# A change to a kernel

A Trainium2 kernel in raw Bass. Each change is traced through the code before it is run; then its result is given, and at the end why.

## The inputs

From the reference program:

~~~python
D_MODEL = 1024
BATCH = 1
SEQ = 512
DEPTH = 2
HEAD_DIM = 128
N_Q_HEADS = D_MODEL // HEAD_DIM
N_KV_HEADS = N_Q_HEADS // 4
W_ATT = N_Q_HEADS * HEAD_DIM
W_KV = N_KV_HEADS * HEAD_DIM
W_SC = D_MODEL
SC_WIDTH = 3
W_CF = D_MODEL
CF_WIDTH = 31
GRID_W = 64
Q_BLOCK = 128
ROPE_THETA = 10000.0
RMS_EPS = 1e-6
LN_EPS = 1e-5
SPLITS = (W_SC, W_SC, W_SC, W_SC,
          W_ATT, W_KV, W_KV, W_ATT,
          W_CF, W_CF, W_CF,
          D_MODEL, D_MODEL, D_MODEL)
P_IN = sum(SPLITS)
kernel_name = "hybrid_conv_gqa_conformer_encoder"
_drawn_inputs = setup_inputs
def setup_inputs(seed: int = 0) -> dict:
    key = jax.random.key(seed)
    ks = jax.random.split(key, 16)
    f32 = jnp.float32
    L, D = DEPTH, D_MODEL
    def nrm(k, shape, scale):
        return jax.random.normal(k, shape, f32) * scale
    return {
        "x": nrm(ks[0], (BATCH, SEQ, D), 1.0),
        "norm_pre": 1.0 + nrm(ks[1], (L, D), 0.05),
        "norm_post": 1.0 + nrm(ks[2], (L, D), 0.05),
        "w_in": nrm(ks[3], (L, D, P_IN), D ** -0.5),
        "conv_a_w": nrm(ks[4], (L, SC_WIDTH, W_SC), SC_WIDTH ** -0.5),
        "q_norm": 1.0 + nrm(ks[5], (L, HEAD_DIM), 0.05),
        "k_norm": 1.0 + nrm(ks[6], (L, HEAD_DIM), 0.05),
        "conv_c_w": nrm(ks[7], (L, CF_WIDTH, W_CF), CF_WIDTH ** -0.5),
        "conv_c_b": nrm(ks[8], (L, W_CF), 0.02),
        "ln_c_g": 1.0 + nrm(ks[9], (L, W_CF), 0.05),
        "ln_c_b": nrm(ks[10], (L, W_CF), 0.02),
        "w_out_a": nrm(ks[11], (L, W_SC, D), W_SC ** -0.5),
        "w_out_b": nrm(ks[12], (L, W_ATT, D), W_ATT ** -0.5),
        "w_out_c": nrm(ks[13], (L, W_CF, D), W_CF ** -0.5),
        "w_o": nrm(ks[14], (L, D, D), D ** -0.5),
    }
def setup_inputs(seed=0):
    import zlib
    import numpy as np
    out = dict(_drawn_inputs(seed))
    spreads = {}
    factors = {'q_norm': 8.0, 'k_norm': 8.0, 'ln_c_b': 4.606}
    for name, (base, spread) in spreads.items():
        noise = np.random.default_rng([zlib.crc32(name.encode()), seed]).standard_normal(out[name].shape)
        drawn = base * np.exp(spread * noise) if base else spread * noise
        out[name] = __import__('jax').numpy.asarray(drawn.astype(out[name].dtype))
    for name, factor in factors.items():
        out[name] = (out[name] * factor).astype(out[name].dtype)
    return out
~~~

## The kernel

This version passes the check below. Parts that the changes do not touch are left out, as marked.

~~~python
from contextlib import ExitStack
import numpy as np
import concourse.bass as bass
from concourse import mybir
from concourse.alu_op_type import AluOpType as ALU
F32 = mybir.dt.float32
F32R = mybir.dt.float32r
ACT = mybir.ActivationFunctionType
AX_X = mybir.AxisListType.X
P = 128
D = 1024
SEQ = 512
DEPTH = 2
KC = D // P
TB = SEQ // P
HEADS = KC
KV_HEADS = 2
GROUP = HEADS // KV_HEADS
TAPS_A, TAPS_C = 3, 31
PAD_A, PAD_C = TAPS_A // 2, TAPS_C // 2
RMS_EPS, LN_EPS = 1e-6, 1e-5
# ... lines 22 to 26 left out
UNIT_TILES = ("q", "a_c", "a_x", "a_b", "a_g", "b_g", "c_v", "c_u")
UT = len(UNIT_TILES)
GROUP_SLABS = 2 + GROUP * UT
GROUP_USES = TB + GROUP * UT
SLAB_A = KV_HEADS * GROUP_SLABS
USE_A = KV_HEADS * GROUP_USES
SLAB_B, USE_B = SLAB_A + 2 * KC, USE_A + 2 * KC
# ... lines 34 to 42 stand in the diff
PC_BIAS = PC_C + (KC + 1) * TAPS_C
PC_A = PC_BIAS + KC + 1
PC_LNG = PC_A + KC * TAPS_A
# ... lines 46 to 55 left out
    for gate, out in (("m_a", "w_out_a"), ("m_b", "w_out_b")):
# ... lines 57 to 64 left out
def encoder_kernel(nc, x, slabs, params, pre_gain, post_gain, ident, rot, cos, sin, residual, out):
    with ExitStack() as ctx:
        def sb(name, shape, dt=F32, where=ctx):
            return where.enter_context(nc.sbuf_tensor(name, shape, dt))
        def sem(name):
            return ctx.enter_context(nc.semaphore(name))
# ... lines 71 to 78 stand in the diff
        xres = cc[:, 1:KC + 1, :].rearrange("p (t a) n -> p t (a n)", t=TB)
        raw = sb("raw", [P, 2, KC, P])
        w_hi, w_lo = sb("w_hi", [P, 2, KC, P], F32R), sb("w_lo", [P, 2, KC, P], F32R)
        with ExitStack() as attention_time:
            k_hi, k_lo = (sb(n, [P, SEQ], F32R, attention_time) for n in ("k_hi", "k_lo"))
# ... lines 84 to 91 stand in the diff
        first_hi, first_lo = (a[:].rearrange("p a (b n) -> p (a b) n", n=P) for a in (pt_hi, pt_lo))
# ... lines 93 to 106 stand in the diff
        ca = sb("ca", [P, 2, SEQ])
        val = sb("val", [P, SEQ])
        bval = sb("bval", [P, SEQ])
# ... lines 110 to 113 left out
        ones = sb("ones", [P, 1])
        ln_eps = sb("ln_eps", [P, 1])
        half_neg = sb("half_neg", [P, TB])
# ... lines 117 to 123 stand in the diff
        const_ld, ident_ld, rot_ld, saved, store = sem("const_ld"), sem("ident_ld"), sem("rot_ld"), sem("saved"), sem("store")
        xr_ld = [sem(f"xr_ld{t}") for t in range(TB)]
        pre_ld, post_ld = sem("pre_ld"), sem("post_ld")
        slab_ld = [sem(f"slab_ld{i}") for i in range(2)]
        hi_ready, lo_ready = sem("hi_ready"), sem("lo_ready")
        mm_done = sem("mm_done")
        taken = [sem(f"taken{i}") for i in range(BANKS)]
        setup = sem("setup")
        rot_ready, par_ld, taps_ready = sem("rot_ready"), sem("par_ld"), sem("taps_ready")
        x_ready, x_sq, x_ms, x_r, xn_ready, x_tr, h_hi_ready, h_lo_ready = (
            sem(n) for n in ("x_ready", "x_sq", "x_ms", "x_r", "xn_ready", "x_tr", "h_hi_ready", "h_lo_ready"))
# ... lines 135 to 140 left out
        pt_tr, pt_hi_ready, pt_lo_ready, pv_done = (sem(n) for n in ("pt_tr", "pt_hi_ready", "pt_lo_ready", "pv_done"))
        b_tanh, b_val, b_hi, b_lo = (sem(n) for n in ("b_tanh", "b_val", "b_hi", "b_lo"))
        a_conv, a_tanh, a_val, a_hi, a_lo = (
            sem(n) for n in ("a_conv", "a_tanh", "a_val", "a_hi", "a_lo"))
        c_step, c_ready, c_summed = sem("c_step"), sem("c_ready"), sem("c_summed")
        m_tanh, m_val, y_ready, y_hi, y_lo = (sem(n) for n in ("m_tanh", "m_val", "y_ready", "y_hi", "y_lo"))
        ln_mean, ln_xc, ln_sq, ln_sum, ln_var, ln_sd, ln_r = (
# ... lines 148 to 154 stand in the diff
            return turns + b // BANKS + 2
# ... lines 156 to 165 stand in the diff
            pool.memset(mean_w[:], 1.0 / D).then_inc(setup, 1)
            pool.memset(half_neg[:], -0.5).then_inc(setup, 1)
            pool.memset(ln_eps[:], LN_EPS).then_inc(setup, 1)
            pool.memset(upad[:], 0.0).then_inc(setup, 1)
            pool.memset(axpad[:], 0.0).then_inc(setup, 1)
            pool.memset(rs[:, 0:1], 0.0).then_inc(lo_ready, 2)
            pool.memset(rs[:, 1:2], 0.0).then_inc(mm_done, 2)
# ... lines 173 to 177 left out
            pool.tensor_copy(rot_r[:], rot_f).then_inc(rot_ready, 1)
            def lo(base, s, hi_part=None, to=None):
                if to is None:
                    hi_part, to = w_hi[:, s % 2], w_lo[:, s % 2]
                pool.wait_ge(hi_ready, base + s + 1)
                pool.tensor_tensor(to, raw[:, s % 2], hi_part.bitcast(F32), ALU.subtract)\
                    .then_inc(lo_ready, 1)
# ... lines 185 to 197 stand in the diff
                    with pool.Fori(0, GROUP) as i:
# ... lines 199 to 216 stand in the diff
                act.dma_start(xres[:, t, :], x[t * P:(t + 1) * P, :]).then_inc(xr_ld[t], 16)
                if t == 0:
                    act.dma_start(rot_f, rot).then_inc(rot_ld, 16)
                    act.dma_start(gpre[:], pre_gain[0].broadcast_to((P, D))).then_inc(pre_ld, 16)
                    act.dma_start(ident_sb[:], ident).then_inc(ident_ld, 16)
# ... lines 222 to 263 stand in the diff
                        turns = l * LAYER_TURNS + g * (GROUP_USES // BANKS) + i * (UT // BANKS) + 1
                        u = l * HEADS + g * GROUP + i
                        j = g * GROUP + i
                        rope = kg * (GROUP + 1) + i + 1
                        def exps(t):
                            act.wait_ge(s_nb, u * TB + t + 1)
                            act.activation(probs[:, t, :], ps_s[:], ACT.Exp, bias=nb[:, t:t + 1],
                                           scale=srq[:, t:t + 1], accum_out=rs[:, t:t + 1]).then_inc(s_exp, 1)
# ... lines 272 to 292 left out
                        hi(base, 5, use)
                        exps(2)
                        exps(3)
# ... lines 296 to 302 stand in the diff
                        act.wait_ge(a_val, u + 1)
                        act.activation(p1_hi[:, j, :], val[:], ACT.Copy, scale=0.5).then_inc(a_hi, 1)
                        pt_part(2)
                        hi(base, 8, use)
# ... lines 307 to 320 stand in the diff
                        for s in range(2):
                            hi(base, 2 * s + 2, use)
                            act.wait_ge(taken[(2 * s + 3) % BANKS], taken_at(turns, 2 * s - 1))
                            act.activation(gate[:], bank[2 * s][:], ACT.Tanh, scale=0.5).then_inc(taken[2 * s], 1)
                            if squares:
                                act.wait_ge(ln_xc, l * KC + jj * 2 + s + 1)
                                act.wait_ge(ln_sum, l * (KC + 1) + jj * 2 + 1)
                                act.activation(sq[:, s, :], cc[:, jj * 2 + s + 1, :], ACT.Square).then_inc(ln_sq, 1)
                            hi(base, 2 * s + 3, use)
# ... lines 330 to 335 left out
                base = l * LAYER_SLABS + SLAB_G
                use = l * LAYER_USES + USE_G + 2
                for c in range(KC):
# ... lines 339 to 344 left out
                    if c:
                        act.wait_ge(taken[(c - 1) % BANKS], taken_at(l * LAYER_TURNS + USE_G // BANKS, c - 1))
                    act.activation(gate[:], bank[c % BANKS][:], ACT.Tanh, scale=0.5).then_inc(g_t, 1)
                    act.wait_ge(n_v, n + 1)
                    act.activation(p1_hi[:, c, :], bval[:], ACT.Copy, scale=0.25).then_inc(n_hi, 1)
# ... lines 350 to 373 stand in the diff
            pe.wait_ge(ident_ld, 16)
            def product(out, k, hi_a, lo_a, hi_b, lo_b, first, last):
                pe.matmul(out, hi_a, hi_b, start=first, stop=False)
                pe.matmul(out, hi_a, lo_b, start=False, stop=False)
                return pe.matmul(out, lo_a, hi_b, start=False, stop=last)
            def half_tile(slab, s, turns, b, act_hi, act_lo, part, ready=None, slab_hi=None, slab_lo=None):
# ... lines 380 to 387 left out
                for k in range(part * KC // 2, (part + 1) * KC // 2):
                    mm = product(out, k, slab_hi[:, k, :], slab_lo[:, k, :], act_hi[:, k, :], act_lo[:, k, :],
                                 k == 0, k == KC - 1)
                if part == 1:
                    mm.then_inc(mm_done, 1)
# ... lines 393 to 423 stand in the diff
                        pe.matmul(ps_t[:], rot_r[:], g_hi[:], start=True, stop=False)
                        pe.matmul(ps_t[:], rot_r[:], g_lo[:], start=False, stop=True).then_inc(rot_done, 1)
                    def unit(i, first):
                        base = l * LAYER_SLABS + g * GROUP_SLABS + i * UT + 2
                        turns = l * LAYER_TURNS + g * (GROUP_USES // BANKS) + i * (UT // BANKS) + 1
# ... lines 429 to 435 stand in the diff
                            ts = slice(t * P, (t + 1) * P)
                            if t == 0:
                                pe.wait_ge(q_ms, u + 1)
                            else:
                                pe.wait_ge(s_exp, u * TB + t)
                            product(ps_s[:], 0, r_hi[:, ts], r_lo[:, ts], k_hi[:], k_lo[:], True, True).then_inc(s_done, 1)
                        def turn(b):
# ... lines 443 to 446 left out
                            for t in range(TB):
                                mm = pe.transpose(ps_t[:, t * P:(t + 1) * P], probs[:, t, b * P:(b + 1) * P], ident_sb[:])
# ... lines 449 to 455 left out
                        if first:
                            pe.wait_ge(k_norm, kg + 1)
                            for t in range(TB):
                                mm = pe.transpose(ps_t[:, t * P:(t + 1) * P], k_raw[:, t, :], ident_sb[:])
                            mm.then_inc(k_tr, 1)
                        part(1, 0)
                        if first:
# ... lines 463 to 475 stand in the diff
                            part(2, 0)
                        part(2, 1)
                        scores(0)
                        part(3, 0)
# ... lines 480 to 496 left out
                        part(7, 0)
                        pv(3)
                        part(7, 1)
# ... lines 500 to 505 stand in the diff
                        turns = l * LAYER_TURNS + use_at // BANKS + jj
                        for s in range(2):
                            tile(base, 2 * s, turns, 2 * s)
                            half_tile(base, 2 * s + 1, turns, 2 * s + 1, in_hi, in_lo, 0, (ready, value - KC // 2))
# ... lines 510 to 515 left out
                pe.matmul(ps_s[:], mean_w[:], c_sum, start=True, stop=True).then_inc(ln_var, 1)
                with pe.Fori(0, 2) as jj:
                    for c in range(KC // 2):
                        tile(l * LAYER_SLABS + SLAB_G + jj * 4, c, l * LAYER_TURNS + USE_G // BANKS + jj, c)
# ... lines 520 to 537 stand in the diff
            for t in range(TB):
                dve.wait_ge(xr_ld[t], 16)
                dve.memset(ri[:, t:t + 1], 0.0).then_inc(x_ready, 1)
# ... lines 541 to 543 left out
            def conv_c(n, chunk, turns):
                first = n * TAPS_C
# ... lines 546 to 550 left out
                for m in range(TAPS_C):
# ... lines 552 to 560 left out
                    else:
                        to = (ps_c if m % 2 == 0 else acc1)[:]
                        dve.wait_ge(c_step, first + m - 1)
                        dve.scalar_tensor_tensor(to, source, w, to, ALU.mult, ALU.add).then_inc(c_step, 1)
                    yield
                dve.wait_ge(c_step, first + TAPS_C)
# ... lines 567 to 604 stand in the diff
                    for t in range(TB):
                        k_scaled = dve.tensor_scalar(k_raw[:, t, :], k_raw[:, t, :], rk[:, t:t + 1], None, ALU.mult)
# ... lines 607 to 623 left out
                    def unit(i, first):
# ... lines 625 to 721 left out
                        dve.wait_ge(taken[2], taken_at(turns, 6))
                        dve.wait_ge(mm_done, use + 8)
                        dve.scalar_tensor_tensor(upad[:, PAD_C:PAD_C + SEQ], gate[:], 1.0, bank[3][:], ALU.add, ALU.mult)\
                            .then_inc(taken[3], 1)
# ... lines 726 to 731 stand in the diff
                        turns = l * LAYER_TURNS + use_at // BANKS + jj
                        for s in range(2):
                            j = jj * 2 + s
                            if n == 1:
                                dve.tensor_tensor(cc[:, j + 1, :], cc[:, j + 1, :], ps_o[:], ALU.subtract).then_inc(ln_xc, 1)
                            dve.wait_ge(taken[2 * s], taken_at(turns, 2 * s))
                            dve.wait_ge(mm_done, use + 2 * s + 2)
                            to = y[:, j, :] if n == 0 else bval[:]
# ... lines 740 to 776 left out
                for c in range(KC):
# ... lines 778 to 784 left out
                    dve.scalar_tensor_tensor(val[:], gate[:], 1.0, bank[c % BANKS][:], ALU.add, ALU.mult)\
                        .then_inc(taken[c % BANKS], 1)
                    dve.wait_ge(n_s, n + 1)
                    dve.wait_ge(taken[c % BANKS], taken_at(l * LAYER_TURNS + USE_G // BANKS, c))
                    dve.tensor_tensor(bval[:], val[:], ca[:, 0, :], ALU.mult).then_inc(n_v, 1)
                    dve.wait_ge(n_hi, n + 1)
# ... lines 791 to 815 stand in the diff
    tokens = np.arange(SEQ)
    pos = np.stack([tokens // GRID_W, tokens % GRID_W]).astype(np.float32)
    angle = (inv_freq[None, :, None] * pos[:, None, :]).astype(np.float32)
# ... lines 819 to 829 left out
def kernel(**inputs):
    import concourse.bacc as bacc
    from concourse.bass_utils import run_bass_kernel_spmd
    a = {k: np.asarray(v) for k, v in inputs.items()}
# ... lines 834 to 841 stand in the diff
    by_chunk = lambda v: v.reshape(DEPTH, -1, KC, P).transpose(0, 3, 2, 1)
    params[:DEPTH, :, PC_C + TAPS_C:PC_BIAS] = by_chunk(a["conv_c_w"]).reshape(DEPTH, P, -1)
    params[:DEPTH, :, PC_BIAS + 1:PC_A] = by_chunk(a["conv_c_b"])[..., 0]
# ... lines 845 to 857 left out
    residual = nc.dram_tensor("residual", (SEQ, D), F32).ap()
# ... lines 859 to 862 left out
~~~

## The check

Each version is built for the chip and then run in the instruction-level simulator with its race detector on. The run must end, and the outputs must be finite and agree with the reference within bounds. A version can fail by a data race, a semaphore race, a deadlock, NaN or inf, wrong values, a read of memory that it has not written, or a refusal by the build. The simulator fills memory that was never written with NaN and refuses most reads of bytes that still belong to an earlier tile.

## Change 1, to the kernel above

~~~diff
--- before.py
+++ after.py
@@ -34,9 +34,10 @@
 SLAB_G, USE_G = SLAB_B + 2 * KC, USE_B + 2 * KC
 SLAB_C, USE_C = SLAB_G + KC, USE_G + KC
 SLAB_O, USE_O = SLAB_C + 2 * KC, USE_C + 2 * KC
-QUARTERS = 4
+HALVES = 2
 LAYER_SLABS = SLAB_O + KC
-LAYER_USES = USE_O + QUARTERS * TB
+O_ORDER = ((0, 0), (1, 0), (0, 1), (1, 1), (2, 0), (2, 1), (3, 0), (3, 1))
+LAYER_USES = USE_O + len(O_ORDER)
 BANKS = 4
 LAYER_TURNS = LAYER_USES // BANKS
 PC_C = 0
@@ -71,8 +72,7 @@
         h_hi, h_lo = sb("h_hi", [P, KC, SEQ], F32R), sb("h_lo", [P, KC, SEQ], F32R)
         with ExitStack() as p1_time:
             p1_hi, p1_lo = (sb(n, [P, KC, SEQ], F32R, p1_time) for n in ("p1_hi", "p1_lo"))
-        alt_hi, alt_lo = sb("alt_hi", [P, 2, KC, P], F32R), sb("alt_lo", [P, 2, KC, P], F32R)
-        sb("p1_rest", [P, KC, SEQ])
+        alt_hi, alt_lo = sb("alt_hi", [P, 4, KC, P], F32R), sb("alt_lo", [P, 4, KC, P], F32R)
         p2_hi, p2_lo = sb("p2_hi", [P, KC, SEQ], F32R), sb("p2_lo", [P, KC, SEQ], F32R)
         cc = sb("cc", [P, KC + 1, SEQ])
         c_sum = cc[:, 0, :]
@@ -84,8 +84,10 @@
             v_hi, v_lo = (sb(n, [P, TB, P], F32R, attention_time) for n in ("v_hi", "v_lo"))
             probs = sb("probs", [P, TB, SEQ], F32, attention_time)
             pt_hi, pt_lo = (sb(n, [P, 2, SEQ], F32R, attention_time) for n in ("pt_hi", "pt_lo"))
-            g_hi, g_lo = (sb(n, [P, SEQ], F32R, attention_time) for n in ("g_hi", "g_lo"))
-            r_hi, r_lo = (sb(n, [P, SEQ], F32R, attention_time) for n in ("r_hi", "r_lo"))
+            with ExitStack() as rotation_time:
+                g_hi, g_lo = (sb(n, [P, SEQ], F32R, rotation_time) for n in ("g_hi", "g_lo"))
+                r_hi, r_lo = (sb(n, [P, SEQ], F32R, rotation_time) for n in ("r_hi", "r_lo"))
+            last_hi, last_lo = (sb(n, [P, KC, P], F32R, attention_time) for n in ("last_hi", "last_lo"))
             rope1, rope2 = (sb(n, [P, SEQ], F32, attention_time) for n in ("rope1", "rope2"))
         k_raw = probs[:, 0, :].rearrange("p (t n) -> p t n", t=TB)
         k_junk = probs[:, 1, 0:P]
@@ -93,14 +95,19 @@
         with ExitStack() as y_time:
             y = sb("y", [P, KC, SEQ], F32, y_time)
             sq = sb("sq", [P, 2, SEQ], F32, y_time)
-        xn = sb("xn", [P, 2, D])
-        junk = sb("junk", [P, 2 * D])
-        yo = sb("yo", [P, TB, D])
-        rot_f = sb("attention_rest", [P, 2 * SEQ])[:, 0:P]
+            o_hi, o_lo = (sb(n, [P, 2, KC, P], F32R, y_time) for n in ("o_hi", "o_lo"))
+        xn0 = sb("xn0", [P, D])
+        yo = sb("yo", [P, 2, D])
+        xn1 = sb("xn1", [P, D])
+        xn = (xn0, xn1)
+        junk = sb("junk", [P, D])
+        sb("attention_rest", [P, 4 * D])
+        gpost = sb("gpost", [P, D])
+        rot_f = gpost[:, 0:P]
         cos_sb, sin_sb = sb("cos_sb", [P, SEQ]), sb("sin_sb", [P, SEQ])
         upad = sb("upad", [P, SEQ + 2 * PAD_C])
         axpad = sb("axpad", [P, SEQ + 2 * PAD_A])
-        gpre, gpost = sb("gpre", [P, D]), sb("gpost", [P, D])
+        gpre = sb("gpre", [P, D])
         acc1 = sb("acc1", [P, SEQ])
         gate = sb("gate", [P, SEQ])
         ac_sb = sb("ac_sb", [P, SEQ])
@@ -117,7 +124,8 @@
         ss_x, ms_x, rx = (sb(n, [P, TB]) for n in ("ss_x", "ms_x", "rx"))
         ss_k, ms_k, rk = (sb(n, [P, TB]) for n in ("ss_k", "ms_k", "rk"))
         ms_q, rq, srq = (sb(n, [P, TB]) for n in ("ms_q", "rq", "srq"))
-        ss_o, so, ms_o, ro = sb("ss_o", [P, TB, QUARTERS]), sb("so", [P, TB]), sb("ms_o", [P, TB]), sb("ro", [P, TB])
+        ss_o = sb("ss_o", [P, TB, HALVES])
+        half_ms, ms_o, ro = (sb(n, [P, TB]) for n in ("half_ms", "ms_o", "ro"))
         mx, nb, rs, ri = (sb(n, [P, TB]) for n in ("mx", "nb", "rs", "ri"))
         bank = [ctx.enter_context(nc.psum_tensor(f"bank{i}", [P, SEQ], F32)) for i in range(BANKS)]
         ps_s, ps_t, ps_o, ps_c = (ctx.enter_context(nc.psum_tensor(n, [P, SEQ], F32)) for n in ("ps_s", "ps_t", "ps_o", "ps_c"))
@@ -148,7 +156,7 @@
             sem(n) for n in ("ln_mean", "ln_xc", "ln_sq", "ln_sum", "ln_var", "ln_sd", "ln_r"))
         n_z, n_n, n_t, n_s, g_t, n_v, n_hi, n_lo = (
             sem(n) for n in ("n_z", "n_n", "n_t", "n_s", "g_t", "n_v", "n_hi", "n_lo"))
-        o_sq, o_ss, o_ms, o_r, o_scaled = (sem(n) for n in ("o_sq", "o_ss", "o_ms", "o_r", "o_scaled"))
+        o_sq, o_half, o_ms, o_r, o_scaled = (sem(n) for n in ("o_sq", "o_half", "o_ms", "o_r", "o_scaled"))
         def free_at(turns, b):
             return turns + b // BANKS + 1
         def taken_at(turns, b):
@@ -156,10 +164,16 @@
         block = ctx.enter_context(nc.Block())
         @block.sync
         def _(sp):
-            with sp.Fori(0, DEPTH * LAYER_SLABS // 2) as n2:
+            with sp.Fori(0, DEPTH * LAYER_SLABS // 2 + 1) as n2:
                 for s in range(2):
                     sp.wait_ge(lo_ready, n2 * 2 + s + 1)
                     sp.dma_start(raw[:, s, :, :], slabs[n2, s]).then_inc(slab_ld[s], 16)
+            for t in range(TB):
+                sp.wait_ge(x_ready, DEPTH * TB + t + 1)
+                sp.dma_start(out[t * P:(t + 1) * P, :], xres[:, t, :]).then_inc(store, 16)
+            sp.wait_ge(store, TB * 16)
+            sp.wait_ge(par_ld, (DEPTH + 1) * 16)
+            sp.wait_ge(pre_ld, (DEPTH + 1) * 16)
         @block.gpsimd
         def _(pool):
             pool.memset(ones[:], 1.0).then_inc(setup, 1)
@@ -185,13 +199,17 @@
             def power(ready, value, out, ms, done):
                 pool.wait_ge(ready, value)
                 pool.tensor_tensor(out, ms, half_neg[:, 0:out.shape[1]], ALU.pow).then_inc(done, 1)
+            def x_power(n, t):
+                power(x_ms, n * TB + t + 1, rx[:, t:t + 1], ms_x[:, t:t + 1], x_r)
+            def first_slabs(base):
+                lo(base, 0)
+                lo(base, 1)
+            for t in range(3):
+                x_power(0, t)
+            first_slabs(0)
             with pool.Fori(0, DEPTH) as l:
-                for t in range(TB):
-                    if t == 2:
-                        for s in range(2):
-                            lo(l * LAYER_SLABS, s)
-                    power(x_ms, l * TB + t + 1, rx[:, t:t + 1], ms_x[:, t:t + 1], x_r)
-                with pool.Fori(0, KV_HEADS) as g:
+                x_power(l, 3)
+                def group(g):
                     lo(l * LAYER_SLABS + g * GROUP_SLABS + 2, 0, first_hi, first_lo)
                     lo(l * LAYER_SLABS + g * GROUP_SLABS + 2, 1)
                     power(k_ms, l * KV_HEADS + g + 1, rk[:], ms_k[:], k_r)
@@ -199,18 +217,34 @@
                         base = l * LAYER_SLABS + g * GROUP_SLABS + i * UT + 2
                         u = l * HEADS + g * GROUP + i
                         for s in range(2, UT + 2):
-                            lo(base, s)
+                            own = (last_hi[:], last_lo[:]) if s == UT - 1 else ()
+                            lo(base, s, *own)
                             if s == 2:
                                 power(q_ms, u + 1, rq[:], ms_q[:], q_r)
-                with pool.Fori(0, (SLAB_O - SLAB_A) // 2) as j:
+                group(0)
+                with pool.Fori(1, KV_HEADS) as g:
+                    group(g)
+                with pool.Fori(0, (SLAB_O - SLAB_A) // 2 - 1) as j:
                     for s in range(2):
                         lo(l * LAYER_SLABS + SLAB_A + 2 + j * 2, s)
-                for q in range(1, QUARTERS):
-                    for s in range(2):
-                        hl = (None, None) if q % 2 == 0 else (alt_hi[:, s], alt_lo[:, s])
-                        lo(l * LAYER_SLABS + SLAB_O + 2 * q, s, *hl)
-                for t in range(TB):
+                o_base = l * LAYER_SLABS + SLAB_O
+                for s in range(KC):
+                    if s // 2 == 0:
+                        lo(o_base, s, o_hi[:, s], o_lo[:, s])
+                    elif s // 2 == 1:
+                        lo(o_base, s)
+                    else:
+                        lo(o_base, s, alt_hi[:, s - 4], alt_lo[:, s - 4])
+                def o_power(t):
                     power(o_ms, l * TB + t + 1, ro[:, t:t + 1], ms_o[:, t:t + 1], o_r)
+                o_power(0)
+                o_power(1)
+                x_power(l + 1, 0)
+                x_power(l + 1, 1)
+                o_power(2)
+                x_power(l + 1, 2)
+                first_slabs((l + 1) * LAYER_SLABS)
+                o_power(3)
         @block.scalar
         def _(act):
             for t in range(TB):
@@ -222,42 +256,54 @@
             act.dma_start(cos_sb[:], cos).then_inc(const_ld, 16)
             act.dma_start(sin_sb[:], sin).then_inc(const_ld, 16)
             act.dma_start(par[:], params[0]).then_inc(par_ld, 16)
+            def split(base, s, to=None):
+                act.wait_ge(slab_ld[s % 2], base * 8 + (s // 2 + 1) * 16)
+                act.activation(w_hi[:, s % 2] if to is None else to, raw[:, s % 2], ACT.Copy).then_inc(hi_ready, 1)
             def hi(base, s, use, to=None):
-                act.wait_ge(slab_ld[s % 2], base * 8 + (s // 2 + 1) * 16)
                 act.wait_ge(mm_done, use + (s - 1))
-                act.activation(w_hi[:, s % 2] if to is None else to, raw[:, s % 2], ACT.Copy).then_inc(hi_ready, 1)
-            with act.Fori(0, DEPTH) as l:
-                for t in range(TB):
-                    if t == 2:
-                        for s in range(2):
-                            hi(l * LAYER_SLABS, s, l * LAYER_USES + 2)
-                    act.wait_ge(x_ready, l * TB + t + 1)
-                    if t:
-                        act.wait_ge(x_sq, l * TB + t)
-                    act.activation(junk[:, 0:D], xres[:, t, :], ACT.Square, accum_out=ss_x[:, t:t + 1]).then_inc(x_sq, 1)
-                act.dma_start(residual.rearrange("(t p) n -> p t n", p=P), xres).then_inc(saved, 16)
-                act.wait_ge(par_ld, l * 16 + 16)
-                for n in range(2 * TB):
-                    t, half = n // 2, n % 2
-                    bank_t = (ps_t if half == 0 else ps_s)[:].rearrange("p (c n) -> p c n", c=KC // 2)
-                    act.wait_ge(x_tr, l * 2 * TB + n + 1)
+                split(base, s, to)
+            def x_squares(n, t):
+                act.wait_ge(x_ready, n * TB + t + 1)
+                act.activation(junk[:], xres[:, t, :], ACT.Square, accum_out=ss_x[:, t:t + 1]).then_inc(x_sq, 1)
+            def h_parts(n, t):
+                for half in range(2):
+                    bank_t = (ps_t, ps_s)[half][:].rearrange("p (c n) -> p c n", c=KC // 2)
+                    act.wait_ge(x_tr, n * 2 * TB + 2 * t + half + 1)
                     act.activation(h_hi[:, half * 4:half * 4 + 4, t * P:(t + 1) * P], bank_t, ACT.Copy)\
                         .then_inc(h_hi_ready, 1)
-                with act.Fori(0, KV_HEADS) as g:
+            x_squares(0, 0)
+            split(0, 0)
+            act.wait_ge(x_sq, 1)
+            x_squares(0, 1)
+            split(0, 1)
+            h_parts(0, 0)
+            act.wait_ge(x_sq, 2)
+            x_squares(0, 2)
+            h_parts(0, 1)
+            with act.Fori(0, DEPTH) as l:
+                def group(g, first_group):
                     base = l * LAYER_SLABS + g * GROUP_SLABS
                     use = l * LAYER_USES + g * GROUP_USES + 2
                     kg = l * KV_HEADS + g
                     for t in range(TB):
+                        if first_group and t == 0:
+                            act.wait_ge(x_sq, l * TB + 3)
+                            x_squares(l, 3)
+                            act.dma_start(residual.rearrange("(t p) n -> p t n", p=P), xres).then_inc(saved, 16)
                         act.wait_ge(mm_done, use + t + 1)
-                        if t == 0:
-                            hi(base + 2, 0, use + 1, first_hi)
-                        if t == TB - 1:
-                            hi(base + 2, 1, use + TB)
                         if t:
                             act.wait_ge(k_sq, kg * TB + t)
                         act.activation(k_junk, bank[t][:, 0:P], ACT.Square, accum_out=ss_k[:, t:t + 1])\
                             .then_inc(k_sq, 1)
                         act.activation(v_hi[:, t, :], bank[t][:, P:2 * P], ACT.Copy).then_inc(v_hi_ready, 1)
+                        if first_group and t < 2:
+                            h_parts(l, 2 + t)
+                        if t == 1:
+                            split(base + 2, 0, first_hi)
+                        if t == TB - 1:
+                            split(base + 2, 1)
+                    if first_group:
+                        act.wait_ge(par_ld, l * 16 + 16)
                     def unit(i, first):
                         base = l * LAYER_SLABS + g * GROUP_SLABS + i * UT + 2
                         use = l * LAYER_USES + g * GROUP_USES + i * UT + TB + 2
@@ -296,7 +342,7 @@
                         hi(base, 6, use)
                         act.activation(gate[:], bank[0][:], ACT.Tanh, scale=0.5).then_inc(a_tanh, 1)
                         pt_part(0)
-                        hi(base, 7, use)
+                        hi(base, 7, use, last_hi[:])
                         pt_part(1)
                         act.wait_ge(taken[0], taken_at(turns, 4))
                         act.activation(gate[:], bank[1][:], ACT.Tanh, scale=0.5).then_inc(b_tanh, 1)
@@ -307,14 +353,17 @@
                         act.wait_ge(taken[1], taken_at(turns, 5))
                         act.activation(gate[:], bank[2][:], ACT.Tanh, scale=0.5).then_inc(taken[2], 1)
                         pt_part(3)
-                        hi(base, 9, use)
+                        hi(base, 9, use - 1)
                         act.wait_ge(b_val, u + 1)
                         act.activation(p2_hi[:, j, :], bval[:], ACT.Copy, scale=0.5).then_inc(b_hi, 1)
                     unit(0, True)
                     with act.Fori(1, GROUP) as i:
                         unit(i, False)
-                def gates(stage_slab, stage_use, squares=False):
-                    with act.Fori(0, KC // 2) as jj:
+                group(0, True)
+                with act.Fori(1, KV_HEADS) as g:
+                    group(g, False)
+                def gates(stage_slab, stage_use, squares=False, pairs=KC // 2):
+                    with act.Fori(0, pairs) as jj:
                         base = l * LAYER_SLABS + stage_slab + jj * 4
                         use = l * LAYER_USES + stage_use + jj * 4 + 2
                         turns = l * LAYER_TURNS + stage_use // BANKS + jj
@@ -350,24 +399,55 @@
                 for t in range(TB):
                     act.dma_start(xres[:, t, :], residual[t * P:(t + 1) * P, :]).then_inc(xr_ld[t], 16)
                 act.dma_start(par[:], params[l + 1]).then_inc(par_ld, 16)
-                gates(SLAB_C, USE_C)
+                gates(SLAB_C, USE_C, pairs=KC // 2 - 1)
                 base = l * LAYER_SLABS + SLAB_O
                 use = l * LAYER_USES + USE_O + 2
-                for q in range(QUARTERS):
-                    if q + 1 < QUARTERS:
-                        for s in range(2):
-                            hi(base + 2 * q + 2, s, use + q * TB + 1 - s, alt_hi[:, s] if q % 2 == 0 else None)
-                    for t in range(TB):
-                        act.wait_ge(mm_done, use + q * TB + t + 1)
-                        if q or t:
-                            act.wait_ge(o_sq, (l * QUARTERS + q) * TB + t)
-                        act.activation(junk[:, 0:2 * P], bank[t][:, 0:2 * P], ACT.Square,
-                                       accum_out=ss_o[:, t, q:q + 1]).then_inc(o_sq, 1)
-                act.wait_ge(o_sq, (l + 1) * QUARTERS * TB)
-            for t in range(TB):
-                act.wait_ge(x_ready, DEPTH * TB + t + 1)
-                act.dma_start(out[t * P:(t + 1) * P, :], xres[:, t, :]).then_inc(store, 16)
-            act.wait_ge(store, TB * 16)
+                turns = l * LAYER_TURNS + USE_O // BANKS - 1
+                for s in range(2):
+                    if s == 0:
+                        hi(base - 4, 2, use - 4)
+                    else:
+                        split(base, 0, o_hi[:, 0])
+                        act.wait_ge(mm_done, use - 1)
+                    act.wait_ge(taken[(2 * s + 3) % BANKS], taken_at(turns, 2 * s - 1))
+                    act.activation(gate[:], bank[2 * s][:], ACT.Tanh, scale=0.5).then_inc(taken[2 * s], 1)
+                    if s == 0:
+                        hi(base - 4, 3, use - 4)
+                split(base, 1, o_hi[:, 1])
+                hi(base, 2, use - 2)
+                hi(base, 3, use - 2)
+                def o_squares(n, x_before):
+                    t, half = O_ORDER[n]
+                    act.wait_ge(mm_done, use + n + 1)
+                    act.wait_ge(x_sq, l * TB + x_before)
+                    if n:
+                        act.wait_ge(o_sq, l * len(O_ORDER) + n)
+                    act.activation(junk[:, 0:SEQ], bank[(2 * t + half) % BANKS][:], ACT.Square,
+                                   accum_out=ss_o[:, t, half:half + 1]).then_inc(o_sq, 1)
+                def next_squares(t, o_before):
+                    act.wait_ge(o_sq, l * len(O_ORDER) + o_before)
+                    act.wait_ge(x_sq, (l + 1) * TB + t)
+                    x_squares(l + 1, t)
+                split(base, 4, alt_hi[:, 0])
+                split(base, 5, alt_hi[:, 1])
+                o_squares(0, TB)
+                split(base, 6, alt_hi[:, 2])
+                o_squares(1, TB)
+                split(base, 7, alt_hi[:, 3])
+                o_squares(2, TB)
+                o_squares(3, TB)
+                next_squares(0, 4)
+                next_squares(1, 4)
+                o_squares(4, TB + 2)
+                h_parts(l + 1, 0)
+                o_squares(5, TB + 2)
+                h_parts(l + 1, 1)
+                next_squares(2, 6)
+                o_squares(6, TB + 3)
+                split((l + 1) * LAYER_SLABS, 0)
+                split((l + 1) * LAYER_SLABS, 1)
+                o_squares(7, TB + 3)
+                act.wait_ge(o_sq, (l + 1) * len(O_ORDER))
         @block.tensor
         def _(pe):
             pe.wait_ge(setup, 6)
@@ -393,31 +473,35 @@
             def tile(slab, s, turns, b, act_hi=h_hi, act_lo=h_lo):
                 half_tile(slab, s, turns, b, act_hi, act_lo, 0)
                 half_tile(slab, s, turns, b, act_hi, act_lo, 1)
-            with pe.Fori(0, DEPTH) as l:
-                for n in range(2 * TB):
-                    t, half = n // 2, n % 2
-                    to = ps_t if half == 0 else ps_s
-                    if half == 0:
-                        pe.wait_ge(xn_ready, l * TB + t + 1)
-                    if n >= 2:
-                        pe.wait_ge(h_lo_ready, l * 2 * TB + n - 1)
+            def turn_x(n, t):
+                pe.wait_ge(xn_ready, n * TB + t + 1)
+                for half in range(2):
+                    to = (ps_t, ps_s)[half]
+                    if t:
+                        pe.wait_ge(h_lo_ready, n * 2 * TB + 2 * t + half - 1)
                     for c in range(4):
-                        mm = pe.transpose(to[:, c * P:(c + 1) * P], xn[:, t % 2, (half * 4 + c) * P:(half * 4 + c + 1) * P],
+                        mm = pe.transpose(to[:, c * P:(c + 1) * P], xn[t % 2][:, (half * 4 + c) * P:(half * 4 + c + 1) * P],
                                           ident_sb[:])
                     mm.then_inc(x_tr, 1)
-                with pe.Fori(0, KV_HEADS) as g:
-                    pe.wait_ge(h_lo_ready, l * 2 * TB + 2 * TB)
+            turn_x(0, 0)
+            turn_x(0, 1)
+            with pe.Fori(0, DEPTH) as l:
+                def group(g, first_group):
                     kg = l * KV_HEADS + g
                     base = l * LAYER_SLABS + g * GROUP_SLABS
                     turns = l * LAYER_TURNS + g * (GROUP_USES // BANKS)
                     pe.wait_ge(lo_ready, base + 1 + 3)
                     for t in range(TB):
+                        if first_group:
+                            pe.wait_ge(h_lo_ready, l * 2 * TB + 2 * (t + 1))
                         pe.wait_ge(taken[t], free_at(turns, t))
                         ts = slice(t * P, (t + 1) * P)
                         for k in range(KC):
                             mm = product(bank[t][:, 0:2 * P], k, h_hi[:, k, ts], h_lo[:, k, ts], w_hi[:, :, k, :],
                                          w_lo[:, :, k, :], k == 0, k == KC - 1)
                         mm.then_inc(mm_done, 1)
+                        if first_group and t < 2:
+                            turn_x(l, 2 + t)
                     def rotate(n):
                         pe.wait_ge(rot_ready, 1)
                         pe.wait_ge(g_lo_ready, n)
@@ -429,7 +513,7 @@
                         u = l * HEADS + g * GROUP + i
                         rope = kg * (GROUP + 1) + i + 1
                         def part(s, n):
-                            own = (first_hi, first_lo) if first and s == 0 else (None, None)
+                            own = (first_hi, first_lo) if first and s == 0 else (last_hi, last_lo) if s == UT - 1 else (None, None)
                             half_tile(base, s, turns, s, h_hi, h_lo, n, None, *own)
                         def scores(t):
                             pe.wait_ge(r_lo_ready, rope + 1)
@@ -463,13 +547,12 @@
                             pe.wait_ge(rope1_ready, kg + 1)
                             rotate(rope)
                             part(1, 1)
+                            part(2, 0)
                         pe.wait_ge(q_sq, u + 1)
                         for t in range(TB):
                             mm = pe.matmul(ps_s[:, t:t + 1], val[:, t * P:(t + 1) * P], ones[:], start=True, stop=True)
                         mm.then_inc(q_ss, 1)
-                        if first:
-                            part(2, 0)
-                        else:
+                        if not first:
                             part(1, 1)
                         rotate(rope + 1)
                         if not first:
@@ -500,6 +583,9 @@
                     unit(0, True)
                     with pe.Fori(1, GROUP) as i:
                         unit(i, False)
+                group(0, True)
+                with pe.Fori(1, KV_HEADS) as g:
+                    group(g, False)
                 def projection(slab_at, use_at, ready, value, in_hi, in_lo):
                     with pe.Fori(0, KC // 2) as jj:
                         base = l * LAYER_SLABS + slab_at + jj * 4
@@ -520,18 +606,36 @@
                 projection(SLAB_C, USE_C, n_lo, l * KC + KC, p1_hi, p1_lo)
                 base = l * LAYER_SLABS + SLAB_O
                 turns = l * LAYER_TURNS + USE_O // BANKS
-                for q in range(QUARTERS):
-                    o_hi, o_lo = (w_hi, w_lo) if q % 2 == 0 else (alt_hi, alt_lo)
-                    pe.wait_ge(lo_ready, base + 2 * q + 1 + 3)
-                    for t in range(TB):
-                        pe.wait_ge(taken[t], free_at(turns, q * TB + t))
-                        ts = slice(t * P, (t + 1) * P)
-                        for k in range(KC):
-                            if q == 0 and t == 0:
-                                pe.wait_ge(y_lo, l * KC + k + 1)
-                            mm = product(bank[t][:, 0:2 * P], k, p2_hi[:, k, ts], p2_lo[:, k, ts], o_hi[:, :, k, :],
-                                         o_lo[:, :, k, :], k == 0, k == KC - 1)
+                o_pairs = ((o_hi, o_lo), (w_hi, w_lo), (alt_hi[:, 0:2], alt_lo[:, 0:2]), (alt_hi[:, 2:4], alt_lo[:, 2:4]))
+                def o_product(t, pair, chunks=range(KC), first_time=False):
+                    b = 2 * t + pair // 2
+                    to = bank[b % BANKS][:, pair % 2 * 2 * P:(pair % 2 + 1) * 2 * P]
+                    ts = slice(t * P, (t + 1) * P)
+                    pair_hi, pair_lo = o_pairs[pair]
+                    if chunks[0] == 0:
+                        pe.wait_ge(lo_ready, base + 2 * pair + 1 + 3)
+                        if pair % 2 == 0:
+                            pe.wait_ge(taken[b % BANKS], free_at(turns, b))
+                    for k in chunks:
+                        if first_time:
+                            pe.wait_ge(y_lo, l * KC + k + 1)
+                        mm = product(to, k, p2_hi[:, k, ts], p2_lo[:, k, ts], pair_hi[:, :, k, :], pair_lo[:, :, k, :],
+                                     k == 0, k == KC - 1)
+                    if pair % 2 == 1:
                         mm.then_inc(mm_done, 1)
+                o_product(0, 0, range(KC - 1), True)
+                o_product(1, 0, range(KC - 1))
+                o_product(0, 0, range(KC - 1, KC), True)
+                o_product(1, 0, range(KC - 1, KC))
+                for pair in range(1, 4):
+                    o_product(0, pair)
+                    o_product(1, pair)
+                for t in (2, 3):
+                    for half in range(HALVES):
+                        o_product(t, 2 * half)
+                        o_product(t, 2 * half + 1)
+                        if t == 2:
+                            turn_x(l + 1, half)
         @block.vector
         def _(dve):
             dve.wait_ge(setup, 6)
@@ -567,38 +671,44 @@
                 dve.tensor_tensor(cc[:, chunk, :], ps_c[:], acc1[:], ALU.add).then_inc(c_ready, 1)
                 dve.wait_ge(c_ready, n + 2)
                 dve.tensor_tensor(c_sum, c_sum, cc[:, chunk, :], ALU.add).then_inc(c_summed, 1)
-            with dve.Fori(0, DEPTH) as l:
-                def normed(t):
-                    dve.wait_ge(x_sq, l * TB + t + 1)
-                    dve.tensor_scalar(ms_x[:, t:t + 1], ss_x[:, t:t + 1], 1.0 / D, RMS_EPS, ALU.mult, ALU.add).then_inc(x_ms, 1)
-                    if t == 0:
-                        dve.wait_ge(pre_ld, l * 16 + 16)
-                    dve.wait_ge(x_r, l * TB + t + 1)
-                    if t >= 2:
-                        dve.wait_ge(x_tr, l * 2 * TB + 2 * (t - 1))
-                    dve.scalar_tensor_tensor(xn[:, t % 2, :], xres[:, t, :], rx[:, t:t + 1], gpre[:], ALU.mult, ALU.mult)\
-                        .then_inc(xn_ready, 1)
-                normed(0)
-                normed(1)
-                for n in range(2 * TB):
-                    t, half = n // 2, n % 2
-                    bank_t = (ps_t if half == 0 else ps_s)[:].rearrange("p (c n) -> p c n", c=KC // 2)
-                    dve.wait_ge(h_hi_ready, l * 2 * TB + n + 1)
+            def normed(n, t):
+                dve.wait_ge(x_sq, n * TB + t + 1)
+                dve.tensor_scalar(ms_x[:, t:t + 1], ss_x[:, t:t + 1], 1.0 / D, RMS_EPS, ALU.mult, ALU.add).then_inc(x_ms, 1)
+                if t == 0:
+                    dve.wait_ge(pre_ld, n * 16 + 16)
+                dve.wait_ge(x_r, n * TB + t + 1)
+                if t >= 2:
+                    dve.wait_ge(x_tr, n * 2 * TB + 2 * (t - 1))
+                dve.scalar_tensor_tensor(xn[t % 2][:], xres[:, t, :], rx[:, t:t + 1], gpre[:], ALU.mult, ALU.mult)\
+                    .then_inc(xn_ready, 1)
+            def h_rests(n, t):
+                for half in range(2):
+                    bank_t = (ps_t, ps_s)[half][:].rearrange("p (c n) -> p c n", c=KC // 2)
+                    dve.wait_ge(h_hi_ready, n * 2 * TB + 2 * t + half + 1)
                     dve.tensor_tensor(h_lo[:, half * 4:half * 4 + 4, t * P:(t + 1) * P], bank_t,
                                       h_hi[:, half * 4:half * 4 + 4, t * P:(t + 1) * P].bitcast(F32), ALU.subtract)\
                         .then_inc(h_lo_ready, 1)
-                    if half == 1 and t + 2 < TB:
-                        normed(t + 2)
-                with dve.Fori(0, KV_HEADS) as g:
-                    dve.wait_ge(const_ld, 2 * 16)
-                    dve.wait_ge(saved, l * 16 + 16)
+            normed(0, 0)
+            normed(0, 1)
+            h_rests(0, 0)
+            normed(0, 2)
+            h_rests(0, 1)
+            with dve.Fori(0, DEPTH) as l:
+                def group(g, first_group):
                     kg = l * KV_HEADS + g
                     for t in range(TB):
+                        if first_group and t == 0:
+                            normed(l, 3)
                         dve.wait_ge(v_hi_ready, kg * TB + t + 1)
                         dve.wait_ge(k_sq, kg * TB + t + 1)
                         dve.tensor_copy(k_raw[:, t, :], bank[t][:, 0:P]).then_inc(k_copied, 1)
                         dve.tensor_tensor(v_lo[:, t, :], bank[t][:, P:2 * P], v_hi[:, t, :].bitcast(F32), ALU.subtract)\
                             .then_inc(taken[t], 1)
+                        if first_group and t < 2:
+                            h_rests(l, 2 + t)
+                    if first_group:
+                        dve.wait_ge(const_ld, 2 * 16)
+                        dve.wait_ge(saved, l * 16 + 16)
                     dve.tensor_scalar(ms_k[:], ss_k[:], 1.0 / P, RMS_EPS, ALU.mult, ALU.add).then_inc(k_ms, 1)
                     dve.wait_ge(k_r, kg + 1)
                     dve.wait_ge(k_copied, kg * TB + TB)
@@ -726,6 +836,9 @@
                     unit(0, True)
                     with dve.Fori(1, GROUP) as i:
                         unit(i, False)
+                group(0, True)
+                with dve.Fori(1, KV_HEADS) as g:
+                    group(g, False)
                 def merged(use_at, n, conv=None):
                     def two_chunks(jj):
                         use = l * LAYER_USES + use_at + jj * 4 + 2
@@ -791,25 +904,42 @@
                     dve.wait_ge(n_v, n + 1)
                     minus(p1_lo[:, c, :], bval[:], 0.25, p1_hi[:, c, :], n_lo)
                 merged(USE_C, 2)
-                for q in range(QUARTERS):
-                    for t in range(TB):
-                        dve.wait_ge(o_sq, (l * QUARTERS + q) * TB + t + 1)
-                        dve.tensor_copy(yo[:, t, q * 2 * P:(q + 1) * 2 * P], bank[t][:, 0:2 * P])\
-                            .then_inc(taken[t], 1)
-                        if q == QUARTERS - 1:
-                            n = l * TB + t + 1
-                            dve.tensor_reduce(so[:, t:t + 1], ss_o[:, t, :], AX_X, ALU.add).then_inc(o_ss, 1)
-                            dve.wait_ge(o_ss, n)
-                            dve.tensor_scalar(ms_o[:, t:t + 1], so[:, t:t + 1], 1.0 / D, RMS_EPS, ALU.mult, ALU.add).then_inc(o_ms, 1)
-                            if t == 0:
-                                dve.wait_ge(post_ld, l * 16 + 16)
-                            dve.wait_ge(xr_ld[t], l * 16 + 32)
-                            dve.wait_ge(o_r, n)
-                            dve.wait_ge(taken[t], taken_at(l * LAYER_TURNS + USE_O // BANKS, q * TB + t))
-                            dve.scalar_tensor_tensor(yo[:, t, :], yo[:, t, :], ro[:, t:t + 1], gpost[:], ALU.mult, ALU.mult)\
-                                .then_inc(o_scaled, 1)
-                            dve.wait_ge(o_scaled, n)
-                            dve.tensor_tensor(xres[:, t, :], xres[:, t, :], yo[:, t, :], ALU.add).then_inc(x_ready, 1)
+                def half_square(t):
+                    dve.wait_ge(o_sq, l * len(O_ORDER) + O_ORDER.index((t, 0)) + 1)
+                    dve.tensor_scalar(half_ms[:, t:t + 1], ss_o[:, t, 0:1], 1.0 / D, RMS_EPS, ALU.mult, ALU.add)\
+                        .then_inc(o_half, 1)
+                def finished(t):
+                    n = l * TB + t + 1
+                    dve.wait_ge(o_sq, l * len(O_ORDER) + O_ORDER.index((t, 1)) + 1)
+                    dve.wait_ge(o_half, n)
+                    dve.tensor_scalar(ms_o[:, t:t + 1], ss_o[:, t, 1:2], 1.0 / D, half_ms[:, t:t + 1], ALU.mult, ALU.add)\
+                        .then_inc(o_ms, 1)
+                    if t == 0:
+                        dve.wait_ge(post_ld, l * 16 + 16)
+                    dve.wait_ge(xr_ld[t], l * 16 + 32)
+                    dve.wait_ge(o_r, n)
+                    for half in range(HALVES):
+                        b = 2 * t + half
+                        cols = slice(half * SEQ, (half + 1) * SEQ)
+                        dve.scalar_tensor_tensor(yo[:, t % 2, cols], bank[b % BANKS][:], ro[:, t:t + 1], gpost[:, cols],
+                                                 ALU.mult, ALU.mult).then_inc(taken[b % BANKS], 1)
+                    for half in range(HALVES):
+                        b = 2 * t + half
+                        dve.wait_ge(taken[b % BANKS], taken_at(l * LAYER_TURNS + USE_O // BANKS, b))
+                    dve.tensor_tensor(xres[:, t, :], xres[:, t, :], yo[:, t % 2, :], ALU.add).then_inc(x_ready, 1)
+                half_square(0)
+                half_square(1)
+                finished(0)
+                finished(1)
+                normed(l + 1, 0)
+                normed(l + 1, 1)
+                half_square(2)
+                h_rests(l + 1, 0)
+                finished(2)
+                h_rests(l + 1, 1)
+                normed(l + 1, 2)
+                half_square(3)
+                finished(3)
 def rope_tables():
     n_freq = P // 4
     inv_freq = (np.float32(THETA) ** (-np.arange(n_freq, dtype=np.float32) / np.float32(n_freq))).astype(np.float32)
@@ -834,8 +964,8 @@
     f32 = np.float32
     blocks = {n: a[n].reshape(DEPTH, KC, P, -1, P) for n in ("w_in", "w_out_a", "w_out_b", "w_out_c", "w_o")}
     order = slab_order()
-    slabs = np.empty((DEPTH * LAYER_SLABS // 2, 2, P, KC, P), f32)
-    flat = slabs.reshape(DEPTH, LAYER_SLABS, P, KC, P)
+    slabs = np.zeros((DEPTH * LAYER_SLABS // 2 + 1, 2, P, KC, P), f32)
+    flat = slabs[:-1].reshape(DEPTH, LAYER_SLABS, P, KC, P)
     for n, (name, b) in enumerate(order):
         flat[:, n] = blocks[name][:, :, :, b, :].transpose(0, 2, 1, 3)
     params = np.zeros((DEPTH + 1, P, PC_N), f32)
~~~

### Trace

1. Hunks in order.
- Constants: eight whole-bank O uses replace sixteen; `O_ORDER` added.
- Buffers: `alt_*` grows to four slabs; `last_*` overlays `g_*`/`r_*`; `o_*` joins `y_time`; `xn`, `yo`, `junk` are re-placed; `rot_f` moves into `gpost`.
- Small tiles and semaphores: `half_ms`, `o_half`.
- SP: one extra slab pair, and the output stores.
- Pool, ACT, PE, DVE: x normalisation of layer l+1 is spread over layer l's O stage and the first K/V products.
- PE unit: `part(2, 0)` moves ahead of the `q_sq` wait.
- Host: zero slab pair appended.

2. Space. `p1` is 16+16 KiB; `alt_hi` and `alt_lo` are 4·4 = 16 KiB each, so they replace alt 8+8 plus `p1_rest` 16. The attention region is k 4, v 4, probs 8, pt 8, g/r 8 (reused by `last_*` 8), rope 4 = 36 KiB. `y` 16 + `sq` 4 + `o_*` 16 = 36. `xn0` 4, `yo` 8, `xn1` 4, `junk` 4, rest 16 = 36. No growth, and `gpost` lies outside the overlay.

3. Uses. USE_A=72, USE_B=88, USE_G=104, USE_C=112, USE_O=128, LAYER_USES=136, LAYER_TURNS=34. The division is exact, so the bank turns stay aligned.

4. Slabs. Pool does 0,1, then each group's 2..35; the last unit's s=8,9 are SLAB_A+0,1. The pair loop, shortened by one, ends at SLAB_O, and the O loop does the eight. `first_slabs` of l+1 continues the sequence. SP's added trip loads two zero slabs; slab n waits `lo_ready` ≥ n+1, and with the initial 2 that means slab n-2 is done. Counts agree.

5. Does `last_hi` overwrite live `g`/`r`? ACT's `hi(base, 7, use, last_hi[:])` comes after `exps(3)`, whose `s_nb` wait follows the fourth score, so PE's rotate and score reads are over. Pool's `last_lo` write waits `hi_ready`. The next write of `g` needs a later PE result, after `part(7, 1)`; the skill's tensor engine page states that matmuls complete in program order. For s=9, `hi(base, 9, use - 1)` waits use+7, while slot 1's last reader, slab 5, is done at use+6.

6. K/V start. `split(base + 2, 0, first_hi)` has no wait of its own, and `first_hi` (16–20 KiB) lies on `junk`. Is `x_squares(l, 3)` finished? `h_parts(l, 3)` precedes the split at t=1 and waits `x_tr`, hence `xn_ready`, `x_r`, `x_ms`, and that `x_sq`. Ordered. `split(base + 2, 1)` follows mm_done use+4, all four K/V products. `v_hi` on `yo` slot 0: ACT has already waited for `x_ready` l·4+4, so every `yo` read is over.

7. Does the start run? ACT at t=0 squares block 3 and waits for product 0, which needs `h_lo_ready` 2 and two slabs; all were prepared earlier. `turn_x(l, 2)` then waits counts 3 and 4, the readers of `ps_t` and `ps_s` from block 1. `h_parts(l,2)`, `h_rests(l,2)`, `turn_x(l,3)` and product 2 (count 6) follow, then product 3 (count 8). No cycle.

8. C's last pair. Three loop trips remain, then the unrolled fourth: `use - 4`, `turns` = USE_O//4 − 1. `hi(base - 4, 2, …)`, tanh of bank 0, `hi(base - 4, 3, …)`, then `mm_done` ≥ use−1 before tanh of bank 2. These are the values the loop gave. `hi(base, 2, use - 2)` waits use−1 and `hi(base, 3, use - 2)` waits use. After the latter every C product is finished, so the unguarded alt splits over `p1_hi` are safe; `alt_lo` follows through `hi_ready`.

9. PSUM in O. b=2t+pair//2: t=0 uses banks 0,1, t=1 banks 2,3, t=2 and 3 the same again. Pair 1 starts in a bank that holds finished pair 0 columns. The skill's PSUM page says `first_mm` clears the bits, not the data, over the whole bank. Is pair 0 still open? Chunk 7 of both pair 0 groups is issued before any pair 1 start, and between the split parts only the other bank is started. Sums survive. The `mm_done` order is (0,0),(1,0),(0,1),(1,1),(2,0)…, equal to `O_ORDER`.

10. O-stage waits. DVE `finished(0)` needs o_sq 3 and `o_power(0)`; `finished(1)` needs o_sq 4. ACT then squares x blocks 0 and 1; pool x0, x1; DVE normed 0, 1. PE (2,0) needs bank 0, released by `finished(0)`; `turn_x(l+1,0)`; `o_squares(4)`, `h_parts 0`, `half_square(2)`, `h_rests 0`. Then (2,1), `turn_x(l+1,1)`, `o_squares(5)`, `h_parts 1`; `finished(2)`, `h_rests 1`; `next_squares(2, 6)`, normed 2; `o_squares(6)`, the two splits, pool `first_slabs`, `o_squares(7)`, `finished(3)`. Each engine's order matches, pool's included. No deadlock.

11. Do the two early splits hit `w_hi` while pair 1 reads it? `o_squares(6)` waits use+7, tile (3,0), the last user of pairs 0 and 1. The remaining pairs are in `alt`. Closed.

12. Scratch. `junk`: O squares wait on `x_sq`, x squares on `o_sq`. `xn0` over `y`: `o_sq` implies that PE passed all `y_lo` waits. `xn[t % 2]` reuse is held by `x_tr`. `yo` slot 0 is rewritten in `finished(2)` after normed blocks had waited on `x_sq`, hence `x_ready`.

13. Arithmetic. `half_ms` = ss0/D + eps; `ms_o` = ss1/D + `half_ms`, one immediate and one [P,1] scalar, a form the skill's Vector page describes. The scaled PSUM read has a single PSUM tensor input.

14. Tail. With l=1, `normed(2, 0)` waits `pre_ld` 48, which needs the in-loop load; those lines are left out, yet `pre_ld` at l·16+16 already requires one per layer. The extra x work reads `xres` only. SP stores after x_ready 9..12.

15. Moved reads. The ACT `par_ld` wait now follows the K/V loop. Any DVE read of `par` before the unit would lose its old order through `h_hi_ready`; lines 607–623 are left out, so that stays open. `part(2, 0)` ahead of `q_sq` needs slab 2; pool does `lo(base, 2)` before `power(q_ms…)`, while ACT's `hi` for it is left out. `rot_f` in `gpost`: no `gpost` load stands in the printed start, so it comes later, likely past pool's copy into `rot_r`.

16. Weighing. No printed line gives a fault. The riskiest new access is the alt split over `p1_hi`, closed by `hi(base, 3, use - 2)`; the `par_ld` move is the remaining doubt, and would be a race. A pass is forecast.

Verdict before the run: it passes the check (chance of passing: 79 in 100).

### Result

The version passed the check.

## Why change 1 passed

A near version failed with a semaphore race:

~~~text
SemaphoreRace: The program ends on core 0 but no engine of the core is ordered after these semaphore increments. Wait for each on core 0 before the program ends (a plain Pool drain also waits for Pool's own DMAs):
  semaphore $122 par_ld: Activation (I-1292) (incremented it to 48)
~~~

From that version to this one:

~~~diff
--- before.py
+++ after.py
@@ -173,4 +173,6 @@
                 sp.dma_start(out[t * P:(t + 1) * P, :], xres[:, t, :]).then_inc(store, 16)
             sp.wait_ge(store, TB * 16)
+            sp.wait_ge(par_ld, (DEPTH + 1) * 16)
+            sp.wait_ge(pre_ld, (DEPTH + 1) * 16)
         @block.gpsimd
         def _(pool):
~~~

The easiest place to break is the end of the program. `par_ld` rises by 16 before the layer loop and by 16 in each of two trips, through `act.dma_start(par[:], params[l + 1])`, so it ends at 48. The highest printed wait inside the loop, `act.wait_ge(par_ld, l * 16 + 16)`, reaches only 32. The closing `sp.wait_ge(par_ld, (DEPTH + 1) * 16)` waits for 48.

The near version lacks this line and the `pre_ld` one. Its message names `par_ld`, the Activation DMA and the value 48, and states the rule: some engine must be ordered after such a DMA increment before the program ends. `pre_ld` is not named; `normed(l + 1, 0)` in the second layer already waits for 48 on it.

The kernel before the change shows no wait for 48 either. There ACT issued the output stores after the last parameter load and then waited on `store`. No message shows what ordered the load for the checker there. The change moves the stores to SP, and in the near version the load is uncovered. A run that isolates what covered it before: not run.

In the body, `hi(base, 3, use - 2)` waits for the last C product before the splits overwrite `p1_hi`.

On a chip. No chip run of this version is shown, and a pass in the simulator leaves that open.

The trace in hindsight. The forecast was right; steps 8 to 11 decided it, and their counts hold when recounted. The real end-of-program risk was missed: step 1 gives SP only "one extra slab pair, and the output stores", leaving out both new waits, and step 14 checks `pre_ld` but never the last `par_ld` increment.

Step 6 is false in "has no wait of its own": `split` waits on `slab_ld`. Step 14 is false in "reads `xres` only": `normed(2, 0)` also reads `gpre`.

The pass settles step 15's doubts about the later `par_ld` wait and `part(2, 0)` for the simulator only. Those doubts, and step 14's `pre_ld` loads, rest on left-out lines.

To carry over. When output stores move to another engine's queue, list every DMA semaphore's final value and find a wait for it before the program ends. A prefetch for a layer that never runs is the first to check.
